# A change to a kernel

A Trainium2 kernel in raw Bass. Each change is traced through the code before it is run; then its result is given, and at the end why.

## The inputs

From the reference program:

~~~python
D_MODEL = 1024
BATCH = 1
SEQ = 256
DEPTH = 1
DEC_BATCH = 8
DEC_SEQ = 1
PAST_LEN = 2048
PAGE_SIZE = 128
D_MIX = D_MODEL
D_A = D_MIX // 2
HEAD_DIM_A = 64
N_HEADS_A = D_A // HEAD_DIM_A
D_B = D_MIX - D_A
N_BLOCKS_B = 8
BLOCK_B = D_B // N_BLOCKS_B
CONV_W = 4
LRU_C = 8.0
R_DECAY = 64
R_AAA = 64
R_GATE = 128
N_COLS_A = 3 * D_A + R_DECAY + R_AAA + R_GATE
N_COLS_B = 2 * D_B
N_COLS = N_COLS_A + N_COLS_B
N_EXPERTS = 32
TOP_K = 4
D_FF = D_MODEL
SWIGLU_LIMIT = 7.0
SWIGLU_ALPHA = 1.702
MOE_BLOCK = 128
RMS_EPS = 1e-6
LN_X_EPS = 64e-5
N_MOD = 6
kernel_name = "hymba_rwkv7_rglru_moe_adaln_step"
F32 = jnp.float32
~~~

The reference program's inputs, by name, type and shape:

~~~text
x_prompt: float32 [1, 256, 1024]
x_sample: float32 [8, 1, 1024]
c_prompt: float32 [1, 1024]
c_sample: float32 [8, 1024]
state_wkv: float32 [1, 8, 8, 64, 64]
state_shift: float32 [1, 8, 1792]
state_conv: float32 [1, 8, 3, 512]
state_lru: float32 [1, 8, 512]
w_ada: float32 [1, 1024, 6144]
b_ada: float32 [1, 6144]
norm1_g: float32 [1, 1024]
norm2_g: float32 [1, 1024]
w_in: float32 [1, 1024, 2816]
rk_mu: float32 [1, 1792]
rk_w0: float32 [1, 512]
rk_w_up: float32 [1, 64, 512]
rk_a0: float32 [1, 512]
rk_a_up: float32 [1, 64, 512]
rk_g_up: float32 [1, 128, 512]
rk_k_k: float32 [1, 512]
rk_k_a: float32 [1, 512]
rk_r_k: float32 [1, 8, 64]
rk_lnx_w: float32 [1, 512]
rk_lnx_b: float32 [1, 512]
lru_conv_w: float32 [1, 4, 512]
lru_conv_b: float32 [1, 512]
lru_w_r: float32 [1, 8, 64, 64]
lru_b_r: float32 [1, 512]
lru_w_i: float32 [1, 8, 64, 64]
lru_b_i: float32 [1, 512]
lru_lambda: float32 [1, 512]
lru_norm_g: float32 [1, 512]
w_out: float32 [1, 1024, 1024]
router_w: float32 [1, 1024, 32]
router_b: float32 [1, 32]
w_gate: float32 [1, 32, 1024, 1024]
b_gate: float32 [1, 32, 1024]
w_up: float32 [1, 32, 1024, 1024]
b_up: float32 [1, 32, 1024]
w_down: float32 [1, 32, 1024, 1024]
b_down: float32 [1, 32, 1024]
final_g: float32 [1024]
~~~

## The kernel

This version passes the check below. Parts that the changes do not touch are left out, as marked.

~~~python
from contextlib import ExitStack
import numpy as np
import concourse.bass as bass
from concourse import mybir
from concourse.alu_op_type import AluOpType as ALU
F32 = mybir.dt.float32
I32 = mybir.dt.int32
ACT = mybir.ActivationFunctionType
AX = mybir.AxisListType.X
P = 128
D = 1024
DC = D // P
T = 256
NB = 8
NT = T + NB
DA = 512
Q = DA // P
HN = 64
H = DA // HN
MA = 14
NROW = NB + 1
EXP_HALF = float(np.exp(-0.5))
CH = 64
LEVELS = CH.bit_length() - 1
CPT = P // CH
NCH = T // CH
E = 32
SLOTS = 64
OVER = 4
NPAR = 94
PARAMS = [("rk_mu", 14), ("rk_w0", 4), ("rk_a0", 4), ("rk_k_k", 4), ("rk_k_a", 4), ("rk_r_k", 4),
          ("rk_lnx_w", 4), ("rk_lnx_b", 4), ("lru_conv_w", 16), ("lru_conv_b", 4), ("lru_b_r", 4),
          ("lru_b_i", 4), ("lru_lambda", 4), ("lru_norm_g", 4), ("norm1_g", 8), ("norm2_g", 8)]
PAT = {}
for _n, _k in PARAMS:
    PAT[_n] = sum(k for _, k in PARAMS[:len(PAT)])
UNITS = [("ada", 512 * j, 512) for j in (0, 2, 1, 3)]
# ... lines 38 to 40 left out
FR = 3
def job_list():
    def ada(*units):
        return [x for j in units for x in ((("ada", j), 1), (("adaT", j), 1))]
    def proj_a(*ms):
        return [(("proj", m), 2) for m in ms]
    def tk(t, *ks):
        return [(("tk", t, k), 1) for k in ks]
    part = lambda j: [(("ada", j), 1)]
    turned = lambda j: [(("adaT", j), 1)]
    proj_b = lambda *ms: [(("proj", m), 1) for m in ms]
    jobs = [(("t", "c"), 1), (("ada", 0), 1)] + [(("xT", c), 1) for c in range(DC)]
    jobs += [(("ada", 2), 1), (("t", "prm"), 1), (("t", "bada"), 1), (("adaT", 0), 1),
             (("adaT", 2), 1)]
    jobs += ada(1, 3) + proj_a(18, 19, 20, 21)
    jobs += [(("t", n), 1) for n in ("shift", "conv", "lru")]
    jobs += part(4) + proj_b(14) + turned(4) + proj_b(15, 16, 17) + part(5)
    for c in range(Q):
        jobs += [(("gr", c), 1), (("gi", c), 1)]
    jobs += turned(5) + proj_a(12, 13) + part(6) + proj_a(4) + turned(6) + proj_a(5)
    jobs += [((k, q), 1) for k in ("lw", "la", "lg") for q in range(Q)]
    jobs += proj_a(6, 7) + part(7) + proj_a(0) + turned(7)
    jobs += [(("kn", q), 1) for q in range(Q)] + proj_a(1, 2) + [(("ssB",), 1)] + proj_a(3)
    jobs += part(8) + proj_a(8) + turned(8) + proj_a(9, 10, 11)
    jobs += part(9) + part(10) + turned(9) + tk(0, 0, 1) + turned(10) + tk(0, 2, 3) + part(11) + turned(11)
    def systems(t):
        jobs = []
        for l in range(LEVELS - 1):
            if l > 0:
                jobs += [(("X", t, g, l), 1) for g in range(2)]
            for g in range(2):
                jobs += [(("XT", t, g, l), 1), (("Y", t, g, l + 1), 1)]
        jobs += [(("XT", t, g, LEVELS - 1), 1) for g in range(2)]
        return jobs + [((k, t, g), 1) for k in ("LV", "Z", "AH") for g in range(2)]
    def pairs(t, *ks):
        return [((k, t, g), 1) for k in ks for g in range(2)]
    def sa(c):
        return [(("SA", c, 0), 1), (("SA", c, 1), 1)]
    jobs += pairs(0, "U", "L", "Ak", "Rb", "Rk")
    jobs += [(("smpT", 0), 1), (("smpT", 1), 1), (("smpB",), 1)] + [(("bo", q), 1) for q in range(Q)]
    jobs += systems(0)
    jobs += [(("so", n), 1) for n in range(3)]
    jobs += sa(0) + tk(1, 0, 1) + [(("SU", 0), 1)] + tk(1, 2, 3)
    jobs += pairs(1, "U") + sa(1) + pairs(1, "L") + [(("SU", 1), 1)] + pairs(1, "Ak", "Rb", "Rk")
    jobs += systems(1)
    x2 = lambda *cs: [(("x2", c), 1) for c in cs]
    mb = lambda *cs: [(("mB", c), 2) for c in cs]
    jobs += sa(2) + [(("Y1", 0), 1), (("SU", 2), 1), (("Y2", 0), 1)] + sa(3) + [(("Y1", 1), 1), (("mu", 0), 1)]
    jobs += [(("Y2", 1), 1), (("syT",), 4)] + x2(0, 1, 2, 3) + [(("mu", 1), 1)] + x2(4, 5, 6, 7)
    jobs += mb(0) + [(("va", 0), 1), (("mu", 2), 1), (("va", 1), 1)] + mb(1) + [(("va", 2), 1)] + mb(2)
    jobs += mb(3) + [(("SU", 3), 1)] + mb(4, 5, 6, 7) + [(("wkv",), 1)]
    jobs += [(("mA", c), 2) for c in range(DC)] + [(("ss2",), 1)]
    jobs += [(("lgT",), 1), (("lg2",), 2)]
    jobs += [(("h2", t, c), 1) for t in range(2) for c in range(2)]
    jobs += [(("rank",), 2), (("cnt",), 1)] + [(("h2", 2, c), 1) for c in range(2)]
    jobs += [(("g2", c), 1) for c in range(2)]
    return jobs
def build(nc, I, O):
    ctx = ExitStack()
    with ctx:
        mem = ctx.enter_context(nc.sbuf_tensor("mem", [P, 53000], F32))
        cnt_i = ctx.enter_context(nc.sbuf_tensor("cnt_i", [1, (OVER + 1) * E + 32], I32))
        ps = [ctx.enter_context(nc.psum_tensor(f"ps{b}", [P, 512], F32)) for b in range(8)]
        x1_dram = nc.dram_tensor("x1_scratch", (P, DC * NT), F32, kind="Internal").ap()
        def view(at, *dims):
            n = int(np.prod(dims))
            flat = mem[:, at:at + n]
            if len(dims) == 1:
                return flat
            names = "abcd"[:len(dims)]
            return flat.rearrange(f"p ({' '.join(names)}) -> p {' '.join(names)}",
                                  **{k: v for k, v in zip(names[1:], dims[1:])})
        class Region:
            def __init__(self, at, end):
                self.at, self.end = at, end
            def take(self, *dims):
                v = view(self.at, *dims)
                self.at += int(np.prod(dims))
                assert self.at <= self.end, (self.at, self.end)
                return v
        keep = Region(49600, 53000)
        ident = keep.take(128)
        ones = keep.take(128)
        iota = keep.take(128)
        prm = keep.take(96)
        modT = keep.take(6 * DC, NROW)
        gatew = keep.take(3, E)
        rankb = keep.take(3, (OVER + 1) * E)
        sel9 = keep.take(NT)
        gate2 = keep.take(D)
        tri = keep.take(128)
        small = keep.take(64)
        eps1, epsx = (small[:, k:k + 1] for k in range(2))
        ssq, rstd = small[:, 8:11], small[:, 12:15]
        squares = view(12288, 3, D)
        wslot = [view(8192 * s, DC, D) for s in range(4)]
        moe = Region(32768, 49600)
        x1T = moe.take(DC, NT)
        h2T = moe.take(DC, NT)
        y = view(32768, 2, D)
        y_s = view(32768 + 2 * D, 512)
        h2tok = moe.take(3, D)
        Xg, XTg, g_sb, sg_sb, u_sb, a_sb, aT_sb, o_sb = (moe.take(512) for _ in range(8))
        bg, bu = moe.take(D), moe.take(D)
        Psel = [moe.take(3, 128) for _ in range(2)]
        PTz = [moe.take(NT) for _ in range(2)]
        selb = [moe.take(64) for _ in range(2)]
        bd = view(32768 + 2 * D + 512, D)
        fslot = [view(4096 * s, DC, 512) for s in range(FR)]
        inv = Region(0, 12288)
        U, X, Y, Ak, XT = (inv.take(8, 128) for _ in range(5))
        Rb, Rk = inv.take(16, 128), inv.take(16, 128)
        Stmp = inv.take(2048)
        sv = inv.take(6, 128)
        wout = view(24576, DC, D)
        dead = Region(24576, 32768)
        z = dead.take(MA, NT)
        sigw, cum, aa, kk = (dead.take(Q, NT) for _ in range(4))
        mid = Region(12288, 24576)
        arp = mid.take(Q, 2, 2, 128)
        bm, kap = mid.take(Q, T), mid.take(Q, T)
        hT = mid.take(DC, NT)
        mixT = hT
        W, gg, yT = mid.take(Q, NT), mid.take(Q, NT), mid.take(Q, NT)
        bv = W
        S = mid.take(2048)
# ... lines 167 to 175 left out
        ST = al.take(NCH + 1, Q, HN)
        LV = ar2.take(8, HN)
# ... lines 178 to 186 left out
        SA = view(ar2.at, 2, DA)
# ... lines 188 to 197 left out
        Z = view(ar2.at, 2, DA)
# ... lines 199 to 230 left out
        def sem(name):
            if name not in sems:
                sems[name] = ctx.enter_context(nc.semaphore(name))
            return sems[name]
# ... lines 235 to 237 left out
        where, taken = {}, [0] * 8
        for k, (name, n) in enumerate(jobs):
            before = taken[k % 8]
            taken[k % 8] += n
            where[name] = (k % 8, k // 8 + 1, before, taken[k % 8])
        def bank(*name):
            return ps[where[name][0]]
        def wait_full(eng, *name):
            b, n, _, _ = where[name]
            eng.wait_ge(bank_full[b], n)
        def wait_out(eng, *name):
            b, _, _, n = where[name]
            eng.wait_ge(bank_out[b], n)
# ... lines 251 to 253 left out
        def signal(eng, ins, name):
            count[name] = count.get(name, 0) + 1
            ins.then_inc(sem(name), 1)
            eng.wait_ge(sem(name), count[name])
        def mark(ins, name):
            count[name] = count.get(name, 0) + 1
            ins.then_inc(sem(name), 1)
        def settle(eng, name):
            eng.wait_ge(sem(name), count[name])
        def ring(n):
            return sem(f"front_loaded{n % FR}"), 16 * (n // FR + 1)
        unit_of = {("ada", c0 // 512): n for n, (what, c0, _) in enumerate(UNITS) if what == "ada"}
        for n, (what, c0, w) in enumerate(UNITS):
            if what == "win":
                unit_of.update({("win", m): n for m in range(c0 // P, (c0 + w) // P)})
# ... lines 269 to 273 left out
        def vcol(name, k=0):
            return prm[:, PAT[name] + k:PAT[name] + k + 1]
        def mod(i, c, rows_):
            return modT[:, i * DC + c, rows_]
        a_order = [n[1] for n, _ in jobs if n[0] == "proj" and n[1] < MA]
        @block.sync
        def _(sp_):
            def rows_in(dst, src, name):
                sp_.dma_start(dst, src).then_inc(sem(name), 16)
            src = {"ada": I["w_ada"], "win": I["w_in"]}
            def unit_in(n):
                what, c0, w = UNITS[n]
                if n >= FR:
                    wait_full(sp_, *last_job[n - FR])
                sp_.dma_start(fslot[n % FR][:, :, 0:w],
                              src[what][0, :, c0:c0 + w].rearrange("(c p) n -> p c n", p=P))\
                   .then_inc(sem(f"front_loaded{n % FR}"), 16)
# ... lines 291 to 315 left out
            def load(e, t, slot, half, signal_sem):
                cs = slice(4 * half, 4 * half + 4)
                sp_.dma_start(wslot[slot][:, cs, :], mats[t][0, bass.ds(e, 1), 512 * half:512 * half + 512, :]
                              .rearrange("a (c p) n -> p (a c) n", p=P)).then_inc(signal_sem, 16)
            def load_both(e, t, slot):
                for half in range(2):
                    load(e, t, slot, half, sem(f"w_loaded{slot}_{half}"))
# ... lines 323 to 345 left out
            def expert_loads(e, r, first=0):
                for t in range(first, 3):
                    slot = (3 * r + t) % 4
                    name = ("down", "gate", "up")[t]
                    for half in range(2):
                        sp_.wait_ge(sem(name + ("_half", "_done")[half]), e - 1 if t == 0 else e)
                        load(e, t, slot, half, sem(f"w_loaded{slot}_{half}"))
# ... lines 353 to 390 left out
            def step(ins, name="pool_done"):
                signal(pool, ins, name)
            def tri_mask(m, cuts):
                step(pool.memset(m, 1.0))
                for v, pattern, base, cm in cuts:
                    step(pool.affine_select(out=v, in_=v, compare_op=ALU.is_ge, fill=0.0, base=base,
                                            pattern=pattern, channel_multiplier=cm))
# ... lines 398 to 474 left out
        def _(act):
            def step(ins, name="act_done"):
                signal(act, ins, name)
            def out(ins, *name):
                ins.then_inc(bank_out[where[name][0]], 1)
# ... lines 480 to 495 left out
            def ada(j):
                k = adas.index(j)
                wait_full(act, "ada", j)
                if k > 1:
                    wait_full(act, "adaT", adas[k - 2])
                out(act.activation(adar[k % 2][:, :], bank("ada", j)[:, :], ACT.Copy), "ada", j)
            def proj_a(*ms):
                for m in ms:
                    wait_full(act, "proj", m)
                    act.wait_ge(sem("derived"), 1)
                    out(act.activation(so[0][:, :, m], bank("proj", m)[:, T - 1:NT], ACT.Copy), "proj", m)
                    mark(act.activation(z[:, m, :], bank("proj", m)[:, 0:NT], ACT.Copy, scale=omm[:, m:m + 1]),
                         "z_part")
# ... lines 509 to 521 left out
            act.wait_ge(sem("wbd_zero"), 1)
            for k, name in enumerate(("lru_w_r", "lru_w_i")):
                w = I[name][0].rearrange("(q h) c d -> h c q d", h=2)
                act.dma_start(wbd[k][0:64, :, 0:64], w[0]).then_inc(sem("ld_wbd"), 16)
# ... lines 526 to 595 left out
            def tk_copies(t, ks):
                for k in ks:
                    wait_full(act, "tk", t, k)
                    out(act.activation(tok[k][:, t, :], bank("tk", t, k)[:, :], ACT.Copy), "tk", t, k)
            def u_copies(t):
                for g in range(2):
                    wait_full(act, "U", t, g)
                    out(act.activation(U[:, 4 * g:4 * g + 4, :].rearrange("p u n -> p (u n)"),
                                       bank("U", t, g)[:, :], ACT.Copy), "U", t, g)
            def xt_copies(t):
                for l in range(LEVELS - 1):
                    for g in range(2):
                        wait_full(act, "XT", t, g, l)
                        out(act.activation(XT[:, 4 * g:4 * g + 4, :].rearrange("p u n -> p (u n)"),
                                           bank("XT", t, g, l)[:, :], ACT.Copy), "XT", t, g, l)
# ... lines 611 to 624 left out
            def y1_copy(t):
                wait_full(act, "Y1", t)
                out(act.activation(yT[:, :, P * t:P * t + P],
                                   bank("Y1", t)[:, :].rearrange("p (q n) -> p q n", q=Q), ACT.Copy), "Y1", t)
            def x2_copies(cs):
                for c in cs:
                    wait_full(act, "x2", c)
                    out(act.activation(x2[:, c, :], bank("x2", c)[:, 0:NT], ACT.Copy), "x2", c)
            def root(k):
                wait_full(act, "va", k)
                n = gn_cols[k].stop - gn_cols[k].start
                out(act.activation(gn_rs[k], bank("va", k)[:, 0:Q * n].rearrange("p (q n) -> p q n", q=Q),
                                   ACT.Sqrt, bias=epsx, scale=1.0 / HN), "va", k)
            def state(dst, src):
                act.dma_start(dst, src).then_inc(sem("states_out"), 16)
# ... lines 640 to 673 left out
            root(0)
            root(1)
            root(2)
            act.wait_ge(sem("sample_state"), 1)
            state(O["wkv_sample"][0].rearrange("b h (s i) j -> (b h s) (i j)", s=2), S[:, :])
            wait_full(act, "wkv")
            out(act.activation(wkvo[0:HN, :, :].rearrange("p q n -> p (q n)"), bank("wkv")[0:HN, :], ACT.Copy),
                "wkv")
            wait_out(act, "wkv")
            state(O["wkv_prompt"].rearrange("a b h i j -> i (a b h) j"),
                  wkvo[0:HN, :, :].rearrange("p q (t j) -> p (q t) j", t=2))
            wait_full(act, "ss2")
            out(act.activation(rs2[:, :], bank("ss2")[:, 0:NT], ACT.Sqrt, bias=eps1, scale=1.0 / D), "ss2")
            for c in range(DC):
                act.wait_ge(sem("h2_scaled"), c + 1)
                mark(act.activation(h2T[:, c, 0:T], h2T[:, c, 0:T], ACT.Identity, bias=mod(3, c, slice(0, 1))),
                     "h2_done")
            wait_full(act, "lgT")
            out(act.activation(lgs[:, :], bank("lgT")[:, 0:NT], ACT.Copy), "lgT")
            for t in range(3):
                for c in range(2):
                    n = P if t < 2 else NB
                    if (t, c) == (0, 0):
                        act.wait_ge(sem("gates_in"), 1)
                        mark(act.activation(ex[:, :, :], ex[:, :, :], ACT.Exp), "gates_exp")
                    wait_full(act, "h2", t, c)
                    out(act.activation(h2tok[0:n, t, 512 * c:512 * c + 512], bank("h2", t, c)[0:n, :], ACT.Copy),
                        "h2", t, c)
            for c in range(2):
                wait_full(act, "g2", c)
                out(act.activation(gate2[0:NROW, 512 * c:512 * c + 512], bank("g2", c)[0:NROW, :], ACT.Copy),
                    "g2", c)
            def x_copy(n):
                act.wait_ge(sem("gathered"), n + 1)
                act.activation(Xg[:, :], ps[2][:, :], ACT.Copy).then_inc(sem("x_copied"), 1)
            def xt_copy(n):
                act.wait_ge(sem("x_turned"), n + 1)
                act.activation(XTg[:, :], ps[3][:, :], ACT.Copy).then_inc(sem("xt_copied"), 1)
            def sigmoid(n):
                act.wait_ge(sem("g_read"), n + 1)
                if not isinstance(n, int) or n > 0:
                    act.wait_ge(sem("glu_done"), n)
                act.activation(sg_sb[:, :], g_sb[:, :], ACT.Sigmoid, scale=1.702).then_inc(sem("sig_done"), 1)
            def at_copy(n):
                act.wait_ge(sem("act_turned"), n + 1)
                act.activation(aT_sb[:, :], ps[3][:, :], ACT.Copy).then_inc(sem("at_copied"), 1)
            def pt_copy(n):
                act.wait_ge(sem("pt_turned"), n + 1)
                act.activation(PTz[0][0:64, :], ps[4][0:64, 0:NT], ACT.Copy).then_inc(sem("pt_copied"), 1)
                act.activation(PTz[1][64:128, :], ps[4][64:128, 0:NT], ACT.Copy).then_inc(sem("pt_copied"), 1)
            def out_copy(n):
                act.wait_ge(sem("down_done"), n + 1)
                act.activation(o_sb[:, :], ps[5][:, :], ACT.Copy).then_inc(sem("out_copied"), 1)
            def block_step(n, last=False):
                sigmoid(n)
                if not last:
                    x_copy(n + 1)
                at_copy(n)
                pt_copy(n)
                if not last:
                    xt_copy(n + 1)
                out_copy(n)
            act.wait_ge(sem("ptz_zero"), 2)
            x_copy(0)
            xt_copy(0)
            for r in range(4):
                block_step(r)
            with act.Fori(1, E // 4 - 1) as i:
                for r in range(4):
                    block_step(4 * i + r)
            for r in range(4):
                block_step(E - 4 + r, last=(r == 3))
            for k in range(3):
                act.wait_ge(sem("g2_done"), k + 1)
                dst = g2b[:, 512 * k:512 * k + 512] if k < 2 else g2s[:, :]
                act.activation(dst, ps[1 + k][:, :], ACT.Copy).then_inc(sem("g2_copied"), 1)
            for k in range(6):
                t, c = k // 2, k % 2
                n = P if t < 2 else NB
                act.wait_ge(sem("x1_turned"), k + 1)
                act.activation(x1t[0:n, t, 512 * c:512 * c + 512], ps[x1_bank[k]][0:n, :], ACT.Copy)\
                   .then_inc(sem("x1_copied"), 1)
            n = act.alloc_register("act_block")
            c = act.alloc_register("act_over")
            act.wait_ge(sem("router_done"), 1)
            act.reg_load(c, cnt_i[0:1, (OVER + 1) * E:(OVER + 1) * E + 1])
            with act.If(act.snap(c) > 0):
                act.reg_mov(n, E)
                with act.Fori(1, OVER + 1) as b:
                    with act.Fori(0, E) as e:
                        act.reg_load(c, cnt_i[0:1, bass.ds(b * E + e, 1)])
                        with act.If(act.snap(c) > 0):
                            k = act.snap(n)
                            x_copy(k)
                            xt_copy(k)
                            block_step(k, last=True)
                            act.reg_add(n, n, 1)
                        act.nop()
                act.nop()
            act.nop()
            for t in range(3):
                n = P if t < 2 else NB
                act.wait_ge(sem("x3_ready"), t + 1)
                act.activation(fsq[0:n, t, :], gt[0:n, t, :], ACT.Square, accum_out=ssq[0:n, t:t + 1])\
                   .then_inc(sem("ss3_done"), 1)
                act.wait_ge(sem("ss3_done"), t + 1)
                act.activation(rstd[0:n, t:t + 1], ssq[0:n, t:t + 1], ACT.Sqrt, bias=eps1[0:n, :],
                               scale=1.0 / D).then_inc(sem("root3"), 1)
            act.wait_ge(sem("states_out"), 16 * 8)
        @block.vector
        def _(dve):
            def step(ins, name="lanes_done"):
                signal(dve, ins, name)
            def out(ins, *name):
                ins.then_inc(bank_out[where[name][0]], 1)
            def tt(o, a, b, op, name="lanes_done"):
                step(dve.tensor_tensor(o, a, b, op), name)
            def ts(o, a, s1, s2, op0, op1=ALU.bypass, name="lanes_done"):
                step(dve.tensor_scalar(o, a, s1, s2, op0, op1), name)
            def stt(o, a, s, b, op0, op1, name="lanes_done"):
                step(dve.scalar_tensor_tensor(out=o, in0=a, scalar=s, in1=b, op0=op0, op1=op1), name)
            step(dve.memset(cT[:, :, :], 0.0), "ct_zero")
            step(dve.memset(wbd[0][:, :, :], 0.0))
            step(dve.memset(wbd[1][:, :, :], 0.0), "wbd_zero")
            step(dve.memset(xflat[:, :, :], 0.0), "xflat_zero")
# ... lines 799 to 821 left out
            def adaT(j):
                wait_full(dve, "adaT", j)
                out(dve.tensor_tensor(modT[:, 4 * j:4 * j + 4, :],
                                      bank("adaT", j)[:, 0:64].rearrange("p (g r) -> p g r", g=4)[:, :, 0:NROW],
                                      badaT[:, 4 * j:4 * j + 4].unsqueeze(2).to_broadcast([P, 4, NROW]),
                                      ALU.add), "adaT", j)
                wait_out(dve, "adaT", j)
            def gains(A, scale, norm, cs):
                ts(A[:, cs, :], modT[:, scale * DC + cs.start:scale * DC + cs.stop, :], 1.0, None, ALU.add)
                g_ = prm[:, PAT[norm] + cs.start:PAT[norm] + cs.stop]
                tt(A[:, cs, :], A[:, cs, :], g_.unsqueeze(2).to_broadcast([P, cs.stop - cs.start, NROW]), ALU.mult)
            def affine(v, A, shift, cs, name):
                tt(v[:, cs, T:NT], v[:, cs, T:NT], A[:, cs, 1:NROW], ALU.mult)
                tt(v[:, cs, T:NT], v[:, cs, T:NT], modT[:, shift * DC + cs.start:shift * DC + cs.stop, 1:NROW],
                   ALU.add)
                for c in range(cs.start, cs.stop):
                    mark(dve.tensor_scalar(v[:, c, 0:T], v[:, c, 0:T], A[:, c, 0:1], mod(shift, c, slice(0, 1)),
                                           ALU.mult, ALU.add), name)
# ... lines 840 to 888 left out
            def mix_shift(*ms):
                for m in ms:
                    wait_full(dve, "proj", m)
                    dve.wait_ge(sem("z_part"), a_order.index(m) + 1)
                    out(dve.scalar_tensor_tensor(out=z[:, m, 1:T], in0=bank("proj", m)[:, 0:T - 1],
                                                 scalar=vcol("rk_mu", m), in1=z[:, m, 1:T],
                                                 op0=ALU.mult, op1=ALU.add), "proj", m)
                    mark(dve.scalar_tensor_tensor(out=z[:, m, T:NT], in0=shiftT[:, :, m], scalar=vcol("rk_mu", m),
                                                  in1=z[:, m, T:NT], op0=ALU.mult, op1=ALU.add), "z_done")
            def z_ready(*ms):
                for m in ms:
                    wait_out(dve, "proj", m)
                dve.wait_ge(sem("z_done"), max(a_order.index(m) for m in ms) + 1)
# ... lines 902 to 985 left out
            for q in range(Q):
                mark(dve.scalar_tensor_tensor(out=cum[:, q, :], in0=z[:, q, :], scalar=vcol("rk_r_k", q),
                                              in1=z[:, 4 + q, :], op0=ALU.mult, op1=ALU.mult), "rk_done")
            for k, src in enumerate((zr, zk, W, kk, aa, zv)):
                mark(dve.tensor_copy(smp[:, k, :, :], src[:, :, T:NT]), "smp_done")
            wend = sp[:, 0:8, :].rearrange("p a b -> p (a b)")[:, 0:Q * NCH].rearrange("p (q c) -> p q c", q=Q)
# ... lines 992 to 998 left out
            def l_masks(t):
                for g in range(2):
                    u = slice(4 * g, 4 * g + 4)
                    wait_full(dve, "L", t, g)
                    out(dve.tensor_tensor(X[:, u, :], grp(bank("L", t, g)), four(mL[0]), ALU.mult), "L", t, g)
                for g in range(2):
                    u = slice(4 * g, 4 * g + 4)
                    wait_out(dve, "L", t, g)
                    tt(X[:, u, :], X[:, u, :], four(ident), ALU.add, name="x_init")
            def pair_masks(t):
                for k, dst, m, n0 in (("Ak", Ak, m_su, 0), ("Rb", Rb, m_iu, 8 * t), ("Rk", Rk, m_iu, 8 * t)):
                    for g in range(2):
                        wait_full(dve, k, t, g)
                        out(dve.tensor_tensor(dst[:, n0 + 4 * g:n0 + 4 * g + 4, :], grp(bank(k, t, g)), four(m),
                                              ALU.mult), k, t, g)
# ... lines 1014 to 1027 left out
            def sa_sum(c):
                t, r = c // CPT, slice(CH * (c % CPT), CH * (c % CPT) + CH)
                for g in range(2):
                    gc = slice(256 * g, 256 * g + 256)
                    wait_full(dve, "SA", c, g)
                    wait_out(dve, "Z", t, g)
                    out(dve.tensor_tensor(SA[r, t, gc], bank("SA", c, g)[r, 0:256], Z[r, t, gc], ALU.add),
                        "SA", c, g)
            def state_sum(c):
                wait_full(dve, "SU", c)
                b = bank("SU", c)[:, 0:Q * HN].rearrange("p (q n) -> p q n", q=Q)
                out(dve.tensor_tensor(ST[:, c + 1, :, :], b, ST[:, c, :, :], ALU.add), "SU", c)
                wait_out(dve, "SU", c)
                tt(ST[:, c + 1, :, :], ST[:, c + 1, :, :], wend[:, :, c].unsqueeze(2).to_broadcast([P, Q, HN]),
                   ALU.mult, name="state_done")
            def y_sum(t):
                wait_full(dve, "Y2", t)
                wait_out(dve, "Y1", t)
                yt = yT[:, :, P * t:P * t + P]
                out(dve.tensor_tensor(yt, bank("Y2", t)[:, :].rearrange("p (q n) -> p q n", q=Q), yt, ALU.add),
                    "Y2", t)
            def centre(k):
                n = gn_cols[k].stop - gn_cols[k].start
                wait_full(dve, "mu", k)
                v = yT[:, :, gn_cols[k]]
                out(dve.scalar_tensor_tensor(out=v, in0=bank("mu", k)[:, 0:Q * n].rearrange("p (q n) -> p q n", q=Q),
                                             scalar=-1.0 / HN, in1=v, op0=ALU.mult, op1=ALU.add), "mu", k)
                wait_out(dve, "mu", k)
                tt(gn_sq[k], v, v, ALU.mult, name=f"squares{k}")
            def inverted(k, name):
                wait_out(dve, "va", k)
                step(dve.reciprocal(gn_rs[k], gn_rs[k]), name)
            def gated(k):
                v = yT[:, :, gn_cols[k]]
                tt(v, v, gn_rs[k], ALU.mult)
                dve.wait_ge(sem("gates_ready"), Q)
                tt(v, v, gg[:, :, gn_cols[k]], ALU.mult)
                tt(mixT[:, 0:Q, gn_cols[k]], v, bv[:, :, gn_cols[k]], ALU.add, name="mixA_done")
            def mixing(k, cs, dst, base):
                for c in cs:
                    wait_full(dve, k, c)
                    if k == "mB":
                        wait_out(dve, "x2", c)
                    b = bank(k, c)
                    out(dve.scalar_tensor_tensor(out=dst[:, c, 0:T], in0=b[:, 0:T], scalar=mod(2, c, slice(0, 1)),
                                                 in1=base[:, c, 0:T], op0=ALU.mult, op1=ALU.add), k, c)
                    tmp = x1tmp[c % 2]
                    out(dve.tensor_tensor(tmp, b[:, T:NT], mod(2, c, slice(1, NROW)), ALU.mult), k, c)
                    wait_out(dve, k, c)
                    tt(dst[:, c, T:NT], base[:, c, T:NT], tmp, ALU.add, name=k + "_added")
            def key_sums(row, half, name):
                Tv = Stmp.rearrange("p (i j) -> p i j", j=HN)
                hs = slice(16 * half, 16 * half + 16)
                mark(dve.tensor_reduce(sv[:, row, hs], Tv[:, hs, :], AX, ALU.add), name)
# ... lines 1082 to 1146 left out
            wait_full(dve, "lg2")
            b = bank("lg2")[:, 0:96].rearrange("p (t e) -> p t e", t=3)
            out(dve.tensor_copy(lgt[:, 0:2, :], b[:, 0:2, :]), "lg2")
            out(dve.tensor_copy(lgt[0:NB, 2, :], b[0:NB, 2, :]), "lg2")
            wait_out(dve, "lg2")
            for t in range(3):
                mark(dve.max(top[:, t, :], lgt[:, t, :]), "top_done")
            settle(dve, "top_done")
            over = lambda v: v.to_broadcast([P, 3, E])
            mark(dve.tensor_tensor(ex[:, :, :], lgt[:, :, :], over(top[:, :, 0:1]), ALU.subtract), "gates_in")
            mark(dve.tensor_tensor(eq[:, :, :], lgt[:, :, :], over(top[:, :, 3:4]), ALU.is_equal), "lanes_done")
            tt(msk[:, :, :], lgt[:, :, :], over(top[:, :, 3:4]), ALU.is_gt)
            mark(dve.tensor_reduce(sc[:, :, 0:1], msk[:, :, :], AX, ALU.add), "lanes_done")
            flat = lambda v: v.rearrange("p t e -> p (t e)")
            step(dve.tensor_tensor_scan(flat(ce), flat(seg), flat(eq), 0.0, ALU.mult, ALU.add))
            tt(ce[:, :, :], ce[:, :, :], over(sc[:, :, 0:1]), ALU.add)
            stt(ce[:, :, :], ce[:, :, :], 4.0, eq[:, :, :], ALU.is_le, ALU.mult)
            tt(msk[:, :, :], msk[:, :, :], ce[:, :, :], ALU.add, name="mask_done")
            dve.wait_ge(sem("gates_exp"), 1)
            tt(ex[:, :, :], ex[:, :, :], msk[:, :, :], ALU.mult)
            step(dve.tensor_reduce(sc[:, :, 1:2], ex[:, :, :], AX, ALU.add))
            step(dve.reciprocal(sc[:, :, 1:2], sc[:, :, 1:2]))
            tt(gatew[:, :, :], ex[:, :, :], over(sc[:, :, 1:2]), ALU.mult, name="gatew_done")
            wait_full(dve, "rank")
            b = bank("rank")[:, 0:96].rearrange("p (t e) -> p t e", t=3)
            out(dve.scalar_tensor_tensor(out=lgt[:, 0:2, :], in0=b[:, 0:2, :], scalar=1.0, in1=msk[:, 0:2, :],
                                         op0=ALU.add, op1=ALU.mult), "rank")
            out(dve.scalar_tensor_tensor(out=lgt[0:NB, 2, :], in0=b[0:NB, 2, :], scalar=1.0,
                                         in1=msk[0:NB, 2, :], op0=ALU.add, op1=ALU.mult), "rank")
            wait_out(dve, "rank")
            def places(k):
                mark(dve.tensor_scalar(rankb[:, :, E * k:E * k + E], lgt[:, :, :], -1.0 - SLOTS * k, None, ALU.add),
                     "places_done")
            def counts():
                step(dve.tensor_copy(gatew[64:72, 2, :], gatew[0:8, 2, :]), "gatew_done")
                for k in range(1, OVER + 1):
                    places(k)
                for k in range(OVER + 1):
                    ts(cnt_i[0:1, E * k:E * k + E], lbase[0:1, :], float(-SLOTS * k), 0.0, ALU.add, ALU.max)
                step(dve.tensor_reduce(cnt_i[0:1, (OVER + 1) * E:(OVER + 1) * E + 1], cnt_i[0:1, E:2 * E], AX,
                                       ALU.max), "router_done")
            places(0)
            wait_full(dve, "cnt")
            out(dve.tensor_copy(lbase[0:1, :], bank("cnt")[0:1, 0:E]), "cnt")
            wait_out(dve, "cnt")
            settle(dve, "places_done")
            def select(n, k, e, buf, turned):
                if turned is not None:
                    dve.wait_ge(sem("pt_turned"), turned)
                    dve.wait_ge(sem("up_done"), turned)
                for t in range(3):
                    m = P if t < 2 else NB
                    dve.tensor_scalar(Psel[buf][0:m, t, :], iota[0:m, :], rankb[0:m, t, bass.ds(k, 1)], None,
                                      ALU.is_equal).then_inc(sem("selected"), 1)
                dve.tensor_scalar(selb[buf][0:E, :], ones[0:E, 0:64], ident[0:E, bass.ds(e, 1)], None,
                                  ALU.mult).then_inc(sem("selected"), 1)
            def glu_g(n):
                dve.wait_ge(sem("gate_done"), n + 1)
                if not isinstance(n, int) or n > 0:
                    dve.wait_ge(sem("act_ready"), n)
                dve.tensor_scalar(g_sb[:, :], ps[0][:, :], 7.0, None, ALU.min).then_inc(sem("g_read"), 1)
            def glu_u(n):
                dve.wait_ge(sem("up_done"), n + 1)
                dve.tensor_scalar(u_sb[:, :], ps[1][:, :], 7.0, -7.0, ALU.min, ALU.max).then_inc(sem("u_read"), 1)
                dve.wait_ge(sem("sig_done"), n + 1)
                dve.tensor_tensor(g_sb[:, :], g_sb[:, :], sg_sb[:, :], ALU.mult).then_inc(sem("glu_done"), 1)
                dve.wait_ge(sem("glu_done"), n + 1)
                dve.wait_ge(sem("u_read"), n + 1)
                if not isinstance(n, int) or n > 0:
                    dve.wait_ge(sem("act_turned"), n)
                dve.scalar_tensor_tensor(out=a_sb[:, :], in0=u_sb[:, :], scalar=1.0, in1=g_sb[:, :],
                                         op0=ALU.add, op1=ALU.mult).then_inc(sem("act_ready"), 1)
            def add_out(n, e):
                if not isinstance(n, int) or n > 0:
                    dve.wait_ge(sem("y_added"), 6 * n)
                for k in range(4):
                    t, h = k // 2, k % 2
                    dve.wait_ge(sem("scattered"), 5 * n + k + 1)
                    v = y[:, t, 512 * h:512 * h + 512]
                    dve.scalar_tensor_tensor(out=v, in0=ps[6 + k % 2][:, :], scalar=gatew[:, t, bass.ds(e, 1)],
                                             in1=v, op0=ALU.mult, op1=ALU.add).then_inc(sem("y_added"), 1)
                dve.wait_ge(sem("scattered"), 5 * n + 5)
                for p0 in (0, 64):
                    v = y_s[p0:p0 + NB, :]
                    dve.scalar_tensor_tensor(out=v, in0=ps[6][p0:p0 + NB, :],
                                             scalar=gatew[p0:p0 + NB, 2, bass.ds(e, 1)], in1=v,
                                             op0=ALU.mult, op1=ALU.add).then_inc(sem("y_added"), 1)
            def y_start():
                dve.wait_ge(sem("gt_turned"), 1)
                step(dve.tensor_copy(gtT[0:E, :], ps[7][0:E, 0:NT]), "gt_copied")
                dve.wait_ge(sem("x1_out"), 16)
                for k in range(5):
                    dve.wait_ge(sem("y_bias"), k + 1)
                    if k < 4:
                        step(dve.tensor_copy(y[:, k // 2, 512 * (k % 2):512 * (k % 2) + 512],
                                             ps[bias_bank[k]][:, :]), "y_started")
                    else:
                        step(dve.tensor_copy(y_s[0:NB, :], ps[bias_bank[4]][0:NB, :]))
                        step(dve.tensor_copy(y_s[64:64 + NB, :], ps[bias_bank[4]][64:64 + NB, :]), "y_started")
            select(0, 0, 0, 0, None)
            counts()
            for n in range(4):
                glu_g(n)
                select(n + 1, n + 1, n + 1, (n + 1) % 2, n if n > 0 else None)
                glu_u(n)
                if n > 0:
                    add_out(n - 1, n - 1)
                else:
                    y_start()
            with dve.Fori(1, E // 4 - 1) as i:
                for r in range(4):
                    n = 4 * i + r
                    glu_g(n)
                    select(n + 1, n + 1, n + 1, (r + 1) % 2, n)
                    glu_u(n)
                    add_out(n - 1, n - 1)
            for r in range(4):
                n = E - 4 + r
                glu_g(n)
                if r < 3:
                    select(n + 1, n + 1, n + 1, (r + 1) % 2, n)
                glu_u(n)
                add_out(n - 1, n - 1)
            add_out(E - 1, E - 1)
            nreg = dve.alloc_register("dve_block")
# ... lines 1272 to 1294 left out
            for h in range(2):
                p0, cs = 64 * h, slice(512 * h, 512 * h + 512)
                tt(g_sb[p0:p0 + NB, :], g2s[p0:p0 + NB, :], y_s[p0:p0 + NB, :], ALU.mult)
            step(dve.tensor_copy(u_sb[0:NB, :], g_sb[64:64 + NB, :]))
            for h in range(2):
                cs = slice(512 * h, 512 * h + 512)
                mark(dve.tensor_tensor(gt[0:NB, 2, cs], (u_sb if h else g_sb)[0:NB, :], x1t[0:NB, 2, cs], ALU.add),
                     "x3_samples")
            settle(dve, "x3_samples")
# ... lines 1304 to 1312 left out
        def _(pe):
            order = [n for n, _ in jobs]
            pos = [0]
            def start(*name):
                assert order[pos[0]] == name, (order[pos[0]], name)
                pos[0] += 1
                b, _, before, _ = where[name]
                if before:
                    pe.wait_ge(bank_out[b], before)
                return ps[b]
            def done(ins, *name):
                ins.then_inc(bank_full[where[name][0]], 1)
            def turn(dst, src):
                return pe.transpose(dst, src, ident[0:src.shape[0], 0:src.shape[0]])
            def rows_turned(name):
                o = start("t", name)
                done(turn(o[:, 0:nrows[name]], rows[name][0:nrows[name], :]), "t", name)
# ... lines 1330 to 1333 left out
            def ada_part(j):
                n = unit_of[("ada", j)]
                w = fslot[n % FR]
                o = start("ada", j)
                pe.wait_ge(*ring(n))
                wait_out(pe, "t", "c")
                for c in range(2):
                    for g in range(4):
                        mm = pe.matmul(o[32 * g:32 * g + 32, :], cT[:, 2 * g + c, :], w[:, 2 * g + c, :],
                                       start=(c == 0), stop=(c == 1))
                done(mm, "ada", j)
            def ada_turned(j):
                o = start("adaT", j)
                wait_out(pe, "ada", j)
                pe.wait_ge(sem("fold_ready"), 1)
                for g in range(4):
                    mm = pe.matmul(o[:, 16 * g:16 * g + 16], adar[adas.index(j) % 2][:, P * g:P * g + P], fold[:, 0:16],
                                   start=True, stop=True)
                done(mm, "adaT", j)
            def ada(*js):
                for j in js:
                    ada_part(j)
                    ada_turned(j)
# ... lines 1357 to 1396 left out
            for c in range(Q):
                pe.wait_ge(sem("conv_done"), c + 1)
                for k, name in enumerate(("gr", "gi")):
                    o = start(name, c)
                    done(pe.matmul(o[:, 0:NT], wbd[k][:, c, :], xc[:, c, :], start=True, stop=True), name, c)
# ... lines 1402 to 1438 left out
            def head(h):
                return slice(64 * (h % 2), 64 * (h % 2) + 64), h // 2
            def unit(h):
                return 4 * (h % 2) + h // 2
            def tk(t, ks):
                tc = slice(P * t, P * t + P)
                srcs = [lambda q: bm[:, q, tc], lambda q: kap[:, q, tc], lambda q: z[:, 8 + q, tc],
                        lambda q: arp[:, q, t, 0, :]]
                for k in ks:
                    o = start("tk", t, k)
                    if k == 2:
                        pe.wait_ge(sem("z_done"), MA)
                    for q in range(Q):
                        mm = turn(o[:, P * q:P * q + P], srcs[k](q))
                    done(mm, "tk", t, k)
            def pair_products(t, *ks):
                tc = slice(P * t, P * t + P)
                pairs = {"U": (bm, 0), "L": (None, 0), "Ak": (kap, 0), "Rb": (bm, 1), "Rk": (kap, 1)}
                for k in ks:
                    for g in range(2):
                        o = start(k, t, g)
                        for j in range(4):
                            rows_, q = head(2 * j + g)
                            a, kind = pairs[k]
                            lhs = arp[rows_, q, t, 0, :] if a is None else a[rows_, q, tc]
                            rhs = bm[rows_, q, tc] if a is None else arp[rows_, q, t, kind, :]
                            mm = pe.matmul(o[:, P * j:P * j + P], lhs, rhs, start=True, stop=True)
                        done(mm, k, t, g)
# ... lines 1467 to 1554 left out
            def y_state(t):
                o = start("Y1", t)
                for h in range(H):
                    rows_, q = head(h)
                    for c in range(CPT):
                        r0 = CH * c
                        mm = pe.matmul(o[rows_, P * q + r0:P * q + r0 + CH], ST[rows_, CPT * t + c, q, :],
                                       arp[rows_, q, t, 1, r0:r0 + CH], start=True, stop=True)
                done(mm, "Y1", t)
# ... lines 1564 to 1578 left out
            def head_sums(name, k, src):
                o = start(name, k)
                n = src.shape[2]
                done(pe.matmul(o[:, 0:Q * n].rearrange("p (q n) -> p q n", q=Q), bones, src, start=True, stop=True),
                     name, k)
            def mean(k):
                if k == 2:
                    wait_out(pe, "syT")
                else:
                    wait_out(pe, "Y2", k)
                head_sums("mu", k, yT[:, :, gn_cols[k]])
            def variance(k):
                pe.wait_ge(sem(f"squares{k}"), 1)
                head_sums("va", k, gn_sq[k])
            def x_turned(cs):
                for c in cs:
                    o = start("x2", c)
                    for t in range(3):
                        n = P if t < 2 else NB
                        mm = turn(o[:, P * t:P * t + n], xtok[0:n, t, P * c:P * c + P])
                    done(mm, "x2", c)
            def mixing(name, cs):
                k0 = Q if name == "mB" else 0
                for c in cs:
                    o = start(name, c)
                    for k in range(k0, k0 + Q):
                        mm = pe.matmul(o[:, 0:NT], wout[:, k, P * c:P * c + P], mixT[:, k, :],
                                       start=(k == k0), stop=(k == k0 + Q - 1))
                    done(mm, name, c)
# ... lines 1608 to 1707 left out
            def h2_turned(ts_):
                for t in ts_:
                    n = P if t < 2 else NB
                    for c in range(2):
                        o = start("h2", t, c)
                        for j in range(4):
                            mm = turn(o[0:n, P * j:P * j + P], h2T[:, 4 * c + j, P * t:P * t + n])
                        done(mm, "h2", t, c)
# ... lines 1716 to 1739 left out
            def y_bias():
# ... lines 1741 to 1743 left out
                pe.wait_ge(sem("xt_copied"), 2)
                pe.wait_ge(sem("pt_copied"), 2)
                for k in range(4):
                    t, h = k // 2, k % 2
# ... lines 1748 to 1753 left out
            def gates_turned():
                pe.wait_ge(sem("gatew_done"), 1)
                pe.wait_ge(sem("router_done"), 1)
                turn(ps[7][0:E, 0:128], gatew[:, 0, :])
                turn(ps[7][0:E, 128:256], gatew[:, 1, :])
                turn(ps[7][0:E, 256:NT], gatew[0:NB, 2, :]).then_inc(sem("gt_turned"), 1)
            def gather(n, buf):
                pe.wait_ge(sem("selected"), 4 * n + 4)
                if not isinstance(n, int) or n > 0:
                    pe.wait_ge(sem("x_copied"), n)
                for t in range(3):
                    m = P if t < 2 else NB
                    for h in range(2):
                        mm = pe.matmul(ps[2][64 * h:64 * h + 64, :], Psel[buf][0:m, t, 0:64],
                                       h2tok[0:m, t, 512 * h:512 * h + 512], start=(t == 0), stop=(t == 2))
                mm.then_inc(sem("gathered"), 1)
            def turn_rows(n):
                pe.wait_ge(sem("x_copied"), n + 1)
                if not isinstance(n, int) or n > 0:
                    pe.wait_ge(sem("at_copied"), n)
                for j in range(4):
                    mm = turn(ps[3][:, P * j:P * j + P], Xg[:, P * j:P * j + P])
                mm.then_inc(sem("x_turned"), 1)
            def product(bank_, lhsT, w, bias, buf, name, loaded, t):
# ... lines 1778 to 1781 left out
                for k in range(DC):
# ... lines 1783 to 1785 left out
                    for h in range(2):
                        mm = pe.matmul(bank_[64 * h:64 * h + 64, :], lhsT[:, s0:s0 + 64],
                                       w[:, k, 512 * h:512 * h + 512],
                                       start=(bias is None and k == 0), stop=(k == DC - 1))
                    if k == 3:
                        mm.then_inc(sem(name + "_half"), 1)
                mm.then_inc(sem(name + "_done"), 1)
            def gate_up(n, buf, slot, loaded):
                pe.wait_ge(sem("xt_copied"), n + 1)
                if isinstance(n, int) and n == 0:
                    pe.wait_ge(sem("ld_bias"), 32)
                else:
                    pe.wait_ge(sem("g_read"), n)
                product(ps[0], XTg, wslot[slot[0]], bg, buf, "gate", loaded, 0)
                if not isinstance(n, int) or n > 0:
                    pe.wait_ge(sem("u_read"), n)
                product(ps[1], XTg, wslot[slot[1]], bu, buf, "up", loaded, 1)
            def turn_act(n):
                pe.wait_ge(sem("act_ready"), n + 1)
                pe.wait_ge(sem("xt_copied"), n + 1)
                for j in range(4):
                    mm = turn(ps[3][:, P * j:P * j + P], a_sb[:, P * j:P * j + P])
                mm.then_inc(sem("act_turned"), 1)
            def turn_places(n, buf):
                if not isinstance(n, int) or n > 0:
                    pe.wait_ge(sem("pt_copied"), 2 * n)
                for t in range(3):
                    m = P if t < 2 else NB
                    mm = turn(ps[4][:, P * t:P * t + m], Psel[buf][0:m, t, :])
                mm.then_inc(sem("pt_turned"), 1)
            def down(n, slot, loaded):
                pe.wait_ge(sem("at_copied"), n + 1)
                if not isinstance(n, int) or n > 0:
                    pe.wait_ge(sem("out_copied"), n)
                product(ps[5], aT_sb, wslot[slot[2]], None, 0, "down", loaded, 2)
            def scatter(n, between=lambda k: None):
                pe.wait_ge(sem("out_copied"), n + 1)
                pe.wait_ge(sem("pt_copied"), 2 * n + 2)
                for k in range(4):
                    t, h = k // 2, k % 2
                    if k < 2:
                        if isinstance(n, int) and n == 0:
                            pe.wait_ge(sem("y_started"), 5)
                        else:
                            pe.wait_ge(sem("y_added"), 6 * n)
                    else:
                        pe.wait_ge(sem("y_added"), 6 * n + k - 1)
                    pe.matmul(ps[6 + k % 2][:, :], PTz[h][:, P * t:P * t + P], o_sb[:, :], start=True, stop=True)\
                      .then_inc(sem("scattered"), 1)
                    between(k)
                pe.wait_ge(sem("y_added"), 6 * n + 3)
                for h in range(2):
                    mm = pe.matmul(ps[6][64 * h:64 * h + NB, :], PTz[h][:, T:NT], o_sb[:, :], start=True, stop=True)
                mm.then_inc(sem("scattered"), 1)
            def slots_of(r):
                return [(3 * r + t) % 4 for t in range(3)]
            def loaded_of(rounds, r):
                def loaded(t, half):
                    pe.wait_ge(sem(f"w_loaded{(3 * r + t) % 4}_{half}"), 48 * rounds + 16 * ((3 * r + t) // 4 + 1))
                return loaded
# ... lines 1846 to 1869 left out
            pe.wait_ge(sem("ld_end"), 32)
            pe.wait_ge(sem("u_read"), E)
            pe.wait_ge(sem("x_copied"), E)
            pe.wait_ge(sem("at_copied"), E)
            pe.wait_ge(sem("pt_copied"), 2 * E)
            for k in range(2):
                pe.matmul(ps[1 + k][:, :], sel9[0:NROW, 0:P], gate2[0:NROW, 512 * k:512 * k + 512],
# ... lines 1877 to 1881 left out
            def x1_turned(k):
                t, c = k // 2, k % 2
                n = P if t < 2 else NB
                if k == 2:
                    pe.wait_ge(sem("g2_copied"), 3)
                if k >= 5:
                    pe.wait_ge(sem("x1_copied"), k - 4)
                for j in range(4):
                    mm = turn(ps[x1_bank[k]][0:n, P * j:P * j + P], x1o[:, 4 * c + j, P * t:P * t + n])
                mm.then_inc(sem("x1_turned"), 1)
# ... lines 1892 to 1907 left out
                            def again(t, half):
                                pe.wait_ge(sem("w_again"), 96 * (n - E) + 96)
# ... lines 1910 to 1920 left out
INPUTS = ["x_prompt", "x_sample", "c_prompt", "c_sample", "state_wkv", "state_shift", "state_conv", "state_lru",
# ... lines 1922 to 1925 left out
OUTPUTS = [("y_prompt", (1, T, D)), ("y_sample", (NB, 1, D)), ("wkv_prompt", (1, 1, H, HN, HN)),
# ... lines 1927 to 1929 left out
def kernel(**inputs):
# ... lines 1931 to 1936 left out
    for name in INPUTS:
        a = _np.ascontiguousarray(inputs[name])
        arrays[f"in_{name}_dram"] = a
        ins[name] = nc.dram_tensor(f"in_{name}_dram", a.shape, _mybir.dt.from_np(a.dtype), kind="ExternalInput").ap()
    for name, shape in OUTPUTS:
        outs[name] = nc.dram_tensor(f"out_{name}_dram", shape, _mybir.dt.float32, kind="ExternalOutput").ap()
# ... lines 1943 to 1946 left out
~~~

## The check

Each version is built for the chip and then run in the instruction-level simulator with its race detector on. The run must end, and the outputs must be finite and agree with the reference within bounds. A version can fail by a data race, a semaphore race, a deadlock, NaN or inf, wrong values, a read of memory that it has not written, or a refusal by the build. The simulator fills memory that was never written with NaN and refuses most reads of bytes that still belong to an earlier tile.

## Change 1, to the kernel above

~~~diff
--- before.py
+++ after.py
@@ -101,6 +101,7 @@
         mem = ctx.enter_context(nc.sbuf_tensor("mem", [P, 53000], F32))
         cnt_i = ctx.enter_context(nc.sbuf_tensor("cnt_i", [1, (OVER + 1) * E + 32], I32))
         ps = [ctx.enter_context(nc.psum_tensor(f"ps{b}", [P, 512], F32)) for b in range(8)]
+        DBG = nc.dram_tensor("dbgout", (128, 2048), F32, kind="ExternalOutput").ap()
         x1_dram = nc.dram_tensor("x1_scratch", (P, DC * NT), F32, kind="Internal").ap()
         def view(at, *dims):
             n = int(np.prod(dims))
@@ -733,6 +734,14 @@
                 if not last:
                     xt_copy(n + 1)
                 out_copy(n)
+                if isinstance(n,int) and n==1:
+                    act.wait_ge(sem("out_copied"),2); act.wait_ge(sem("pt_copied"),4);act.wait_ge(sem("at_copied"),2);act.wait_ge(sem("act_ready"),2)
+                    act.wait_ge(sem("glu_done"),2)
+                    act.wait_ge(sem("u_read"),2)
+                    act.wait_ge(sem("g_read"),2)
+                    for k,b_ in enumerate((a_sb,aT_sb,o_sb,u_sb)):
+                        act.dma_start(DBG[0:128,512*k:512*k+512], b_[:, :]).then_inc(sem("dbg"), 16)
+                    act.wait_ge(sem("dbg"),64)
             act.wait_ge(sem("ptz_zero"), 2)
             x_copy(0)
             xt_copy(0)
~~~

### Trace

1. The hunks.
   - Hunk 1 adds `DBG`, a DRAM tensor `(128, 2048)` F32, `ExternalOutput`, beside `x1_dram`. It touches no SBUF or PSUM.
   - Hunk 2 adds a branch to ACT's `block_step`, taken for the Python int `n == 1`. It waits for `out_copied` 2, `pt_copied` 4, `at_copied` 2, `act_ready` 2, `glu_done` 2, `u_read` 2 and `g_read` 2. It then issues four DMAs from `a_sb`, `aT_sb`, `o_sb` and `u_sb` into 512-column parts of `DBG`, with a new semaphore `dbg` +16 each, and waits for 64.

2. How often does the branch run? `for r in range(4): block_step(r)` reaches n = 1 once. Inside `act.Fori`, `4 * i + r` is not an int, so `isinstance` is false. The last Python loop has n = 28..31, and the overflow path passes a register value. One trip in total: `dbg` reaches exactly 64.

3. Are the operands legal? ACT may issue a plain DMA, and source and destination are both F32 of shape [128, 512]. The columns 0..511, 512..1023, 1024..1535 and 1536..2047 fit in 2048 and do not overlap. `sem("dbg")` is created by `sem()` on first use. The four DMAs share it, but only the full sum of 64 is awaited, so no partial count is relied on.

4. Can one of the added waits hang? At this point ACT has passed `out_copy(1)`, which needed `down_done` 2.
   - `down(1)` waits for `at_copied` 2, and `at_copy(1)` waited for `act_turned` 2, which follows `act_ready` 2.
   - `glu_u(1)` gives `u_read` 2 and `glu_done` 2 before it gives `act_ready` 2, and `g_read` 2 came before `sigmoid(1)`.
   - `pt_copied` gains 2 per block, so 4 after `pt_copy(1)`; `out_copied` is 2 after `out_copy(1)`.

   All are reached without anything after the dump, so no cycle arises.

5. Are the bytes written before they are read? `a_sb`, `aT_sb`, `o_sb` and `u_sb` are each written whole, `[:, :]`, for n = 0 and n = 1. The waits `act_ready` 2, `at_copied` 2, `out_copied` 2 and `u_read` 2 cover the n = 1 writers. No unwritten read and no read-after-write gap.

6. Which later writes could meet the DMA reads? First `aT_sb` and `o_sb`: their next writers are `at_copy(2)` and `out_copy(2)` on ACT, issued after `act.wait_ge(sem("dbg"),64)`. Ordered.

7. `a_sb`: its next write is in `glu_u(2)`, after `dve.wait_ge(sem("sig_done"), n + 1)`, and then `glu_done` 3. `sig_done` 3 comes from `sigmoid(2)`, which ACT issues after the `dbg` wait. Ordered through that semaphore.

8. `u_sb`: is its write for n = 2 held too? In `glu_u`, the line `dve.tensor_scalar(u_sb[:, :], ps[1][:, :], 7.0, -7.0, ...)` stands before the `sig_done` wait, behind only `up_done` 3.
   - DVE's earlier work in that round is `glu_g(2)`, waiting for `gate_done` 3 and `act_ready` 2, and `select(3, ...)`, waiting for `pt_turned` 2 and `up_done` 2.
   - DVE's preceding `add_out(0, 0)` needs `scattered` 5, which belongs to block 0.

   None of these depends on `dbg`.

9. Could `up_done` 3 itself depend on the dump? `gate_up(2)` waits for `xt_copied` 3, `g_read` 2 and `u_read` 2. `xt_copied` 3 comes from `xt_copy(2)`, which `block_step(1)` runs before `out_copy(1)` and so before the dump. The first thing ACT does after the dump is `sigmoid(2)`, which waits for `g_read` 3, hence for `gate_done` 3. So PE cannot need a post-dump ACT increment before the gate product without a hang. The up product follows it directly with only `u_read` 2 and its load waits. The opening lines of `product` are left out, as is the PE round order; the printed arguments to it include `XTg`, weights and bias, none produced by ACT after the dump.

10. The finding for `u_sb`: the DMA reads it from after `u_read` 2 until `dbg` reaches 64, while DVE may overwrite it once `up_done` is 3. Nothing awaits `dbg` except ACT. A DMA runs on separate engines and the Trainium skill's overview makes unsynchronised access to one memory a real hazard. The existing semaphores order DVE against PE, not against this new reader.

11. Remaining places: `DBG` is read by nobody and written once. It adds an output that the outputs list does not name; numerical results do not depend on it. The extra stall on ACT only delays its later copies.

12. Ranking: the only fault found is the write-after-read on `u_sb` between ACT's fourth dump DMA and DVE's `glu_u(2)`. It is missing from every schedule's ordering, whatever the actual timing. Even if it were not timed to collide, the real outputs would stay right, so the detector's report is the expected first failure. Forecast: a data race.

Verdict before the run: it fails with a data race (chance of passing: 8 in 100).

### Result

The version failed with a data race.

~~~text
RaceCondition: Single-core race (core 0)
WRITE(mem) without proper synchronization with prior op READ(mem) that updates dbg to 64, but this WRITE only waited on dbg >= 0. The prior op is SDMA packets on HWDGE queue of Activation (qActDynamicHW) engines 0,1,2,3,4,5,6,7,8,9,10,11,12,13,14,15 (#22 on engine 0).
Prior Instruction I-1008 : ACT DMACopy out=[dt.float32@dbgout_set+1536:[[2048, 128], [1, 512]]] in=[dt.float32@mem_set+42112:[[53000, 128], [1, 512]]] queue=qActDynamicHW mode=Copy oob_is_err=True cce_op=AluOpType.bypass single_packet=False ant_dge_precooked=True  update:S[dbg]+=16
Current Instruction I-2204 : DVE TensorScalarPtr wait:S[up_done]>=3 out=[dt.float32@mem_set+42112:[[53000, 128], [1, 512]]] in=[dt.float32@ps1_set:[[512, 128], [1, 512]], 7, -7] op0=AluOpType.min reverse0=False op1=AluOpType.max reverse1=False apply_transpose=False is_tensor_scalar_addr=False is_scalar_tensor_tensor=False is_tensor_tensor_scan=False negate_second_output=False  update:S[u_read]++1
~~~

## Trying a fix

Step 8 found it: the fourth dump DMA, I-1008, reads `u_sb` at offset 42112, and `glu_u(2)`, I-2204, overwrites it behind `up_done` 3 while having waited only on `dbg` >= 0. DVE must wait for `dbg` 64 before that write.

~~~diff
--- before.py
+++ after.py
@@ -1217,4 +1217,6 @@
             def glu_u(n):
                 dve.wait_ge(sem("up_done"), n + 1)
+                if isinstance(n, int) and n == 2:
+                    dve.wait_ge(sem("dbg"), 64)
                 dve.tensor_scalar(u_sb[:, :], ps[1][:, :], 7.0, -7.0, ALU.min, ALU.max).then_inc(sem("u_read"), 1)
                 dve.wait_ge(sem("sig_done"), n + 1)
~~~

The wait puts the `u_sb` write, and the `a_sb` write after it, behind all four DMAs; ACT's own wait covers `aT_sb` and `o_sb`. The new risk is a cycle: the dump needs `down_done` 2, while `u_read` 3 and block 1's `y_added` now follow the dump. `down(1)` itself waits for `at_copied` 2 and `out_copied` 1, so none is likely, though PE's round order is left out. The count 64 is reached once. Chance of passing: 93 in 100.

The patched version passed the check.

The patched version passed in the simulator, so the cycle that the forecast weighed does not arise there; it was not run on a chip. The patch cures the fault and keeps the whole dump. It gives up only the overlap of the dump with DVE's `u_sb` write for block 2. The try's word "now" fits `u_read` 3 but not block 1's `y_added`: `add_out(1, 1)` stands after `glu_u(2)`, which already waited for `sig_done` 3, and ACT gives that count only after its `dbg` wait. The same wait already held the `a_sb` write behind the dump, as step 7 found. The remark that no cycle is likely rested partly on PE's left-out round order, as the forecast said.

## Why change 1 failed

In the passing kernel the reader of `u_sb` in this loop is DVE's own `scalar_tensor_tensor` into `a_sb`, and `glu_g(2)` waits for `act_ready` 2 before the overwrite. The rule is that a compute engine's overwrite must be ordered after the completion of a DMA that reads the bytes, here by a wait for the full completion count; the Trainium skill's page on DMA agrees that only the full count shows the transfer is finished.

On a chip nothing holds DVE back either, so the `u_sb` columns of `DBG` could mix block 1 and block 2 (not run). The model's outputs do not read `DBG`, so they would not be harmed by it.

The trace in hindsight. The forecast of the trace was right, and steps 8 to 10 decided it. Steps 6 and 7 hold: `aT_sb` and `o_sb` are next written by ACT after its `dbg` wait, and `a_sb` is held through `sig_done` 3. The doubt in step 9 rested on the left-out opening of `product` and the left-out PE round order; the message settles that no ordering reaches the overwrite. The added `DBG` output of step 11 is no fault, since the patched version keeps it and passes.

To carry over. When a debugging DMA is added that reads working buffers, find the next writer of each buffer and check that it waits, directly or through a chain, for the DMA's full completion count; a wait on the issuing engine covers other engines only where their next write depends on a later instruction of that engine.
